# A change to a kernel

A Trainium2 kernel in Tile. Each change is traced through the code before it is run; then its result is given, and at the end why.

## The inputs

From the reference program:

~~~python
D_MODEL = 1024
BATCH = 1
SEQ = 1024
DEPTH = 1
HEAD_DIM = 64
RET_HEADS = 8
ATTN_HEADS = 8
ATTN_KV_HEADS = 2
ATTN_GROUP = ATTN_HEADS // ATTN_KV_HEADS
RET_WIDTH = RET_HEADS * HEAD_DIM
ATTN_WIDTH = ATTN_HEADS * HEAD_DIM
KV_WIDTH = ATTN_KV_HEADS * HEAD_DIM
MIX_WIDTH = RET_WIDTH + ATTN_WIDTH
IN_PROJ_WIDTH = 4 * RET_WIDTH + ATTN_WIDTH + 2 * KV_WIDTH
CHUNK = 128
WINDOW = 128
BLOCK = 128
PLE_DIM = 256
FFN_HIDDEN = ((8 * D_MODEL + 767) // 768) * 256
ALPHA = (2.0 * DEPTH) ** 0.25
BETA = (8.0 * DEPTH) ** -0.25
LN_EPS = 1e-5
GN_EPS = 1e-5
NEG_INF = -1e30
kernel_name = "hybrid_retention_swa_deepnorm_encoder"
_drawn_inputs = setup_inputs
def setup_inputs(seed: int = 0) -> dict:
    key = jax.random.key(seed)
    ks = jax.random.split(key, 18)
    nrm = lambda k, shape, scale: jax.random.normal(k, shape, jnp.float32) * scale
    base_log2 = -5.0 - jnp.arange(RET_HEADS, dtype=jnp.float32)
    return {
        "x": nrm(ks[0], (BATCH, SEQ, D_MODEL), 1.0),
        "p": nrm(ks[1], (DEPTH, BATCH, SEQ, PLE_DIM), 1.0),
        "w_in": nrm(ks[2], (DEPTH, D_MODEL, IN_PROJ_WIDTH), D_MODEL ** -0.5),
        "ret_decay_fwd": base_log2[None] + nrm(ks[3], (DEPTH, RET_HEADS), 0.1),
        "ret_decay_bwd": base_log2[None] + nrm(ks[4], (DEPTH, RET_HEADS), 0.1),
        "ret_gn_gain": 1.0 + nrm(ks[5], (DEPTH, RET_WIDTH), 0.02),
        "attn_sink": nrm(ks[6], (DEPTH, ATTN_HEADS), 0.5),
        "w_out": nrm(ks[7], (DEPTH, MIX_WIDTH, D_MODEL), BETA * MIX_WIDTH ** -0.5),
        "ln1_gain": 1.0 + nrm(ks[8], (DEPTH, D_MODEL), 0.02),
        "ln1_bias": nrm(ks[9], (DEPTH, D_MODEL), 0.02),
        "w_ffn_gate": nrm(ks[10], (DEPTH, D_MODEL, FFN_HIDDEN), D_MODEL ** -0.5),
        "w_ffn_up": nrm(ks[11], (DEPTH, D_MODEL, FFN_HIDDEN), D_MODEL ** -0.5),
        "w_ffn_down": nrm(ks[12], (DEPTH, FFN_HIDDEN, D_MODEL), BETA * FFN_HIDDEN ** -0.5),
        "w_ple_proj": nrm(ks[13], (DEPTH, PLE_DIM, D_MODEL), BETA * PLE_DIM ** -0.5),
        "w_ple_gate": nrm(ks[14], (DEPTH, D_MODEL, D_MODEL), D_MODEL ** -0.5),
        "ln2_gain": 1.0 + nrm(ks[15], (DEPTH, D_MODEL), 0.02),
        "ln2_bias": nrm(ks[16], (DEPTH, D_MODEL), 0.02),
    }
def setup_inputs(seed=0):
    import zlib
    import numpy as np
    out = dict(_drawn_inputs(seed))
    spreads = {}
    factors = {'ret_gn_gain': 8.0,
     'attn_sink': 8.0,
     'ln1_gain': 2.96,
     'ln1_bias': 2.809,
     'ln2_gain': 2.864,
     'ln2_bias': 2.858}
    for name, (base, spread) in spreads.items():
        noise = np.random.default_rng([zlib.crc32(name.encode()), seed]).standard_normal(out[name].shape)
        drawn = base * np.exp(spread * noise) if base else spread * noise
        out[name] = __import__('jax').numpy.asarray(drawn.astype(out[name].dtype))
    for name, factor in factors.items():
        out[name] = (out[name] * factor).astype(out[name].dtype)
    return out
~~~

## The kernel

This version passes the check below. Parts that the changes do not touch are left out, as marked.

~~~python
import concourse.bass as bass
import concourse.tile as tile
from concourse import mybir
F32 = mybir.dt.float32
F32R = mybir.dt.float32r
AF = mybir.ActivationFunctionType
ALU = mybir.AluOpType
AX = mybir.AxisListType
PSUM = bass.MemoryType.PSUM
P = 128
S = 1024
D = 1024
KT = D // P
NT = S // P
HF = 512
NPAIR = 4
HID = 2816
NHID = HID // P
ALPHA = 2.0 ** 0.25
EPS = 1e-5
NKT = 3 * P
WARM = 7
NSC = 2
C_ID, C_DP, C_DN = 0, 128, 256
C_QF, C_QB, C_BASE = 384, 512, 640
C_KF, C_KB, C_MH, C_TWO, C_BD = 1024, 1025, 1026, 1027, 1028
C_W = 1030
C_MF, C_MB = 1030, 1158
def layer(tc, xT, xn, w_first, w_mt, w_out, w_pg, w_pe, pT, w_gu, w_dn,
# ... lines 30 to 34 left out
        def __getattr__(self, name):
            f = getattr(nc.vector, name)
            def g(*args, **kw):
                ins = f(*args, **kw)
                behind_dve[0] = ins.ins.name
                return ins
            return g
    dve = Vector()
    behind_act = [None, False]
    class Scalar:
        def activation(self, *args, **kw):
            ins = nc.scalar.activation(*args, **kw)
            if behind_act[1] and behind_act[0]:
                tc.add_manual_dep(ins.ins, behind_act[0], mybir.DependencyInfo(
                    mybir.DependencyClass.NoSync, mybir.DependencyReason.DATA), reason="order")
            behind_act[0] = ins.ins.name
            return ins
        def dma_start(self, *args, **kw):
            return nc.scalar.dma_start(*args, **kw)
    act = Scalar()
    def in_order(f):
        def g(*args):
            behind_act[1] = True
            f(*args)
            behind_act[1] = False
        return g
# ... lines 61 to 63 left out
    cp = ent(tc.tile_pool(name="cp", bufs=1))
    ps = ent(tc.tile_pool(name="ps", bufs=2, space=PSUM))
    cstack = ent(contextlib.ExitStack())
    big = cstack.enter_context(tc.tile_pool(name="big", bufs=1))
    wp = cstack.enter_context(tc.tile_pool(name="wp", bufs=4))
    dr = ent(tc.tile_pool(name="dr", bufs=1, space=bass.MemoryType.DRAM))
    zd = dr.tile([NT, P, D], F32, name="zd")
    ad = dr.tile([NHID // 2, 4, P, 2, HF], F32, name="ad")
    ud = dr.tile([18, P, S], F32, name="ud")
    ed = dr.tile([NT, P, D], F32, name="ed")
    gd = dr.tile([8, P, 2, HF], F32, name="gd")
    wsd = {p: dr.tile([2, P, D], F32, name=f"ws{p}") for p in (5, 6, 7, 3)}
    uid = [0]
    def nm(s):
        uid[0] += 1
        return f"{s}{uid[0]}"
    def bank(tag, shape=(P, HF)):
        return ps.tile(list(shape), F32, tag=tag, bufs=NB[tag], name=nm("b" + tag))
    NB = {"mm": 2, "s": 2, "t": 2, "o": 2}
    ring = [t for k in range(4) for t in NB if k < NB[t]]
    rot = [0]
    def anybank(shape=(P, HF)):
        rot[0] += 1
        return bank(ring[rot[0] % 8], shape)
    def split(raw, hi, lo):
        act.activation(hi, raw, AF.Copy)
        dve.tensor_tensor(lo, raw, hi.bitcast(F32), ALU.subtract)
    def mm3(o, lh, ll, rh, rl, start, stop):
        pe.matmul(o, lh, rh, start=start, stop=False)
        pe.matmul(o, lh, rl, start=False, stop=False)
        pe.matmul(o, ll, rh, start=False, stop=stop)
    last = {}
    def cmm(key, *args, **kw):
        ins = pe.matmul(*args, **kw)
        if key in last:
            tc.add_manual_dep(ins.ins, last[key], mybir.DependencyInfo(
                mybir.DependencyClass.NoSync, mybir.DependencyReason.DATA), reason="accumulation order")
        last[key] = ins.ins.name
    def rawt(w):
        return wp.tile([P, w], F32, tag="raw", bufs=2, name=nm("raw"))
    def unit2(src, pl=None, tag="w"):
        load, ts = unit2_parts(src, pl, tag)
        load()
        for f in ts[1]:
            f()
        return ts[0]
    def unit2_parts(src, pl=None, tag="w"):
        hold, ts = {}, []
        def load():
            hold["r"] = rawt(2 * HF)
            sp.dma_start(hold["r"], src)
        def cut(i):
            t = (pl or wp).tile([P, 2, HF], F32R, tag=tag, bufs=4, name=nm("w"))
            split(hold["r"][:, i * HF:(i + 1) * HF], t[:, 0, :], t[:, 1, :])
            ts.append(t)
        return load, (ts, [lambda: cut(0), lambda: cut(1)])
    def big16(shape=(P, 2, 2, S)):
        return big.tile(list(shape), F32R, tag="H", bufs=4, name=nm("H"))
    kstack = cstack.enter_context(contextlib.ExitStack())
    kpool = kstack.enter_context(tc.tile_pool(name="kp", bufs=1, reuse_waits="tile"))
    def kt_(tag, bufs, shape=(P, S), dt=F32R):
        return kpool.tile(list(shape), dt, tag=tag, bufs=bufs, name=nm(tag))
    tstack = cstack.enter_context(contextlib.ExitStack())
    tpool = tstack.enter_context(tc.tile_pool(name="tp", bufs=1, reuse_waits="tile"))
    def tt(shape, tag, bufs=None, dt=F32):
        return tpool.tile(list(shape), dt, tag=tag, bufs=bufs, name=nm(tag))
    hs = [slice(h * HF, (h + 1) * HF) for h in range(2)]
    def atile(shape=(P, S), dt=F32):
        return big.tile(list(shape), dt, tag="A", bufs=8, name=nm("A"))
    A = [atile() for _ in range(8)]
    xs, st, wf = [], {}, []
    cst = cp.tile([P, C_W], F32, name="cst")
    masks = cp.tile([P, 2, P], mybir.dt.bfloat16, name="masks")
    ident = cst[:, C_ID:C_ID + P]
    skb = cp.tile([P, 8], F32, name="skb")
    gn = cp.tile([P, 4], F32, name="gn")
    rr = cp.tile([P, 24], F32, name="rr")
    lt = cp.tile([P, 4, 24], F32, name="lt")
    lg = cp.tile([P, 24], F32, name="lg")
    kd = cp.tile([P, 2, 8], F32, name="kd")
    cd = cp.tile([P, 8], F32, name="cd")
    mraw = tt([P, 2, P], "mraw", 1)
    def consts_in():
        sp.dma_start(cst, consts[:, 0:C_W])
        sp.dma_start(mraw, consts[:, C_MF:C_MF + 2 * P].rearrange("p (a b) -> p a b", a=2))
        sp.dma_start(skb, sink.partition_broadcast(P))
        sp.dma_start(gn, gng)
        sp.dma_start(rr[:, 0:16], dec_b.partition_broadcast(P))
        for h in range(2):
            sp.dma_start(rr[64 * h:64 * h + 64, 16:24], dec_c[h].partition_broadcast(64))
    def tables():
        t_, u_, d_, m_ = (lt[:, i, :] for i in range(4))
        pool.tensor_copy(masks, mraw)
        pool.tensor_tensor(t_, cst[:, C_TWO:C_TWO + 1].to_broadcast([P, 24]), rr, ALU.pow)
# ... lines 158 to 173 left out
    TX = {n: tt([P, 2, 4, HF], f"T{n}", dt=F32R) for n in (4, 3)}
    TX[2] = [kt_("k", 4, (P, 2, HF)) for _ in range(4)]
    TX[1] = [kt_(*t, (P, 2, HF)) for t in (("q", 3), ("q", 3), ("q", 3), ("v", 1))]
    def tx(n, e, c):
        return TX[n][c][:, e, :] if n in (1, 2) else TX[n][:, e, c, :]
    def x_sums(c):
        x00, x01, x10, x11 = (A[c + 4 * i][:, hs[j]] for i in range(2) for j in range(2))
        dve.tensor_tensor(x00, x00, x10, ALU.subtract)
        dve.tensor_tensor(x01, x01, x00, ALU.subtract)
        pool.tensor_tensor(x10, x10, x01, ALU.subtract)
        pool.tensor_tensor(x11, x11, x01, ALU.subtract)
    def x_put(c):
        for n, i, j in ((2, 0, 1), (1, 1, 0), (3, 0, 0), (4, 1, 1)):
            split(A[c + 4 * i][:, hs[j]], tx(n, 0, c), tx(n, 1, c))
    def right(p, kt):
        if p < 4:
            i, j = {1: (0, 1), 2: (1, 1), 3: (1, 0)}[p]
            return [xs[4 * i + kt][:, e, hs[j]] for e in range(2)]
        return [tx({4: 4, 5: 1, 6: 2, 7: 3}[p], e, kt) for e in range(2)]
    late = []
    slots = [0]
    def op_tile():
        slots[0] += 1
        if (slots[0] - 1) % 6 < 2:
            return tt([P, 2, HF], "u", 2, F32R)
        return wp.tile([P, 2, HF], F32R, tag="w", bufs=4, name=nm("w"))
    class Proj:
        def __init__(self, n, tiles):
            self.n, self.tiles = n, tiles
            self.out = []
            self.raw, self.ops, self.bank, self.s = {}, {}, {}, {}
        def load(self):
            for i in range(2):
                r = rawt(2 * HF) if self.n % 2 == 0 else tt([P, 2 * HF], "rw", 2)
                sp.dma_start(r, w_mt[self.tiles[i][0]])
                for j in range(2):
                    self.raw[i, j] = r[:, hs[j]]
        def sums(self):
            a = self.raw
            s1, s0, s2, s3 = (tt([P, HF], "ss", 6) for _ in range(4))
            pool.tensor_tensor(s1, a[1, 0], a[1, 1], ALU.add)
            pool.tensor_tensor(s0, s1, a[0, 0], ALU.subtract)
            pool.tensor_tensor(s2, a[1, 0], a[0, 0], ALU.subtract)
            pool.tensor_tensor(s3, a[0, 1], s0, ALU.subtract)
            self.s = {5: s1, 6: s0, 7: s2, 3: s3}
        def prep(self, p):
            if p == (2 if self.n < 2 else 1):
                self.sums()
            src = self.s[p] if p in self.s else self.raw[{1: (0, 0), 2: (0, 1), 4: (1, 1)}[p]]
            t = self.ops[p] = op_tile()
            split(src, t[:, 0, :], t[:, 1, :])
        def mm(self, p):
            g = {1: 0, 2: 0, 6: 1, 7: 1, 4: 1, 5: 2, 3: 2}[p]
            first = p in (1, 6, 5)
            if first:
                self.bank[g] = anybank()
            b, w = self.bank[g], self.ops[p]
            for kt in range(4):
                c = slice(kt * P, (kt + 1) * P)
                rh, rl = right(p, kt)
                mm3c(b, w[:, 0, c], w[:, 1, c], rh, rl, first and kt == 0, kt == 3)
        def post(self, p, k):
            X, Y, Z = (self.bank.get(g) for g in range(3))
# ... lines 237 to 255 left out
        def finish(self, i, k):
            idx, kind = self.tiles[i]
            t = self.out[i]
            if kind != "keep":
                late.append((k + 2, lambda: sp.dma_start(ud[idx], t)))
    def mm3c(o, lh, ll, rh, rl, start, stop):
        pe.matmul(o, lh, rh, start=start, stop=False, skip_group_check=True)
        pe.matmul(o, lh, rl, start=False, stop=False, skip_group_check=True)
        pe.matmul(o, ll, rh, start=False, stop=stop, skip_group_check=True)
    AVI, RKI, RQI, AQI, RGI, RVI = 0, (None, 1, 4, 7), (None, 2, 5, 8), (None, 3, 6, 9), (10, 11, 12, 13), (14, 15, 16, 17)
    S_ = "store"
# ... lines 267 to 269 left out
    NPJ = len(projs)
# ... lines 271 to 276 left out
    def pahead(upto):
        while pdone[0] < min(upto, len(punits)):
            pr, p = punits[pdone[0]]
            pr.prep(p)
            if p == 7 and pr.n and pr.n + 1 < len(projs):
                projs[pr.n + 1].load()
            pdone[0] += 1
    def slope(i, g):
        return 2.0 ** -(i + 4 * g + 1)
    def conv_q(i, raw, qs, cs=None, gs=(0, 1)):
        for c in cs or [slice(0, S)]:
            for g in gs:
                sc_ = 0.125 / slope(i, g)
                a = slice(64 * g, 64 * g + 64)
                z = slice(64 * (1 - g), 64 * (1 - g) + 64)
                act.activation(qs[g][a, c], raw[a, c], AF.Copy, scale=sc_)
                dve.scalar_tensor_tensor(qs[g][z, c], raw[a, c], sc_, qs[g][a, c].bitcast(F32), ALU.mult, ALU.subtract)
        return qs
    k1, kz, q0 = [], [], []
    def keys(c):
        if not k1:
            k1.extend(kt_("k", 4) for _ in range(2))
            kz.extend(kt_("k", 4) for _ in range(2))
            for g in range(2):
                pool.memset(kz[g][64 * (1 - g):64 * (1 - g) + 64, :].bitcast(F32), 0.0)
        for g in range(2):
            a = slice(64 * g, 64 * g + 64)
            z = slice(64 * (1 - g), 64 * (1 - g) + 64)
            act.activation(k1[g][a, c], first[1][a, c], AF.Copy)
            dve.tensor_tensor(kz[g][a, c], first[1][a, c], k1[g][a, c].bitcast(F32), ALU.subtract)
            act.activation(k1[g][z, c], first[1][a, c], AF.Copy)
    def queries(c):
        if not q0:
            q0.extend(kt_("q", 3) for _ in range(2))
        conv_q(0, first[0], q0, [c])
    ET = mybir.EngineType
    with tc.manual_schedule(engines={ET.PE, ET.DVE, ET.Activation, ET.Pool, ET.SP}):
# ... lines 314 to 320 left out
        for kt in range(KT):
# ... lines 322 to 325 left out
            if kt == 0:
# ... lines 327 to 331 left out
                def first_w(j):
                    wt_ = wp.tile([P, 2, HF], F32R, tag="w", bufs=4, name=nm("w"))
                    wr = w0[:, j * HF:(j + 1) * HF]
                    dve.tensor_copy(wt_[:, 0, :], wr)
                    dve.tensor_tensor(wt_[:, 1, :], wr, wt_[:, 0, :].bitcast(F32), ALU.subtract)
                    return wt_
                wf = [first_w(0)]
            else:
# ... lines 340 to 343 left out
                if kt % 2 == 0:
                    wf = []
                    for i in range(2):
                        t = wp.tile([P, 2, HF], F32R, tag="w", bufs=4, name=nm("w"))
# ... lines 348 to 390 left out
    bpool = bp.enter_context(tc.tile_pool(name="bp", bufs=1, reuse_waits="tile"))
    def bt(shape, tag, bufs=None, dt=F32):
        return bpool.tile(list(shape), dt, tag=tag, bufs=bufs, name=nm(tag))
    pairs = [[first[2], first[3], q0]]
    wsums = {}
    def wsum(chain, q, n):
        if n == 0:
            wsums[chain, q] = atile()
        t = wsums[chain, q]
        x = {"a": ((1, 0), (1, 1), 5), "b": ((1, 0), (0, 0), 7, (1, 1), 6, (0, 1), 3)}[chain][n]
        if type(x) is int:
            pool.dma_start(wsd[x][q], t)
        elif n == 0:
            pool.dma_start(t, w_pg[x[0], 2 * x[1] + q])
        else:
            pool.dma_start(t, w_pg[x[0], 2 * x[1] + q], accum_op=ALU.add)
    queue = []
    def take(k):
        for _ in range(min(k, len(queue))):
            queue.pop(0)()
# ... lines 411 to 413 left out
        def step(h, kt):
            if kt == 0:
                hold["b"] = bank("mm")
            b, w = hold["b"], ws_[kt // 4]
            c = slice((kt % 4) * P, (kt % 4 + 1) * P)
            sl = slice(h * HF, (h + 1) * HF)
            mm3(b, w[:, 0, c], w[:, 1, c], xs[kt][:, 0, sl], xs[kt][:, 1, sl], kt == 0, kt == KT - 1)
            if kt == KT - 1:
                evac(b, h)
        return [load] + cuts, [lambda h=h, kt=kt: step(h, kt) for h in range(2) for kt in range(KT)]
    def enqueue(tiles):
        def both(f, g):
            f()
            g()
# ... lines 428 to 437 left out
    def turned(src, dst):
        def half(h):
            tb = bank("t", (P, 4, P))
            for j in range(4):
                n = 4 * h + j
                pe.transpose(tb[:, j, :], src[:, n * P:(n + 1) * P], ident)
            act.activation(dst[:, 4 * h:4 * h + 4, :], tb, AF.Copy)
        return half
# ... lines 446 to 448 left out
    def rv_load(i):
        if i == 0:
            src = projs[-1].out[1]
        else:
            src = rawt(S)
            sp.dma_start(src, ud[RVI[i]])
        rvs[i] = bt([P, NT, P], "rv", 1)
        return turned(src, rvs[i])
    def load_pair(i):
        r = rawt(S)
        sp.dma_start(r, ud[AQI[i]])
        qs = [kt_("q", 3) for _ in range(2)]
        pairs.append([None, None, qs])
        return lambda g: in_order(conv_q)(i, r, qs, None, (g,))
    def load_rkq(i):
        for j, x in enumerate((RKI, RQI)):
            pairs[i][j] = bt([P, S], "rkq", 3)
            sp.dma_start(pairs[i][j], ud[x[i]])
    class Retention:
# ... lines 468 to 485 left out
        def keys(self, q):
            i = self.i
            tb = bank("t", (P, 2, P))
            for j in range(2):
                n = 2 * q + j
                pe.transpose(tb[:, j, :], self.rk[:, n * P:(n + 1) * P], ident)
            kdec = self.kdec[q] = bt([P, 2, 2, P], "kdec")
            dve.tensor_tensor(kdec, tb.unsqueeze(1).to_broadcast([P, 2, 2, P]),
                              self.kx.unsqueeze(2).to_broadcast([P, 2, 2, P]), ALU.mult)
# ... lines 495 to 507 left out
        def scan(self):
            i, A = self.i, self.A
            for n in range(1, 7):
                dve.scalar_tensor_tensor(A[0][:, n, :], A[0][:, n - 1, :], cd[:, i:i + 1], A[0][:, n, :],
                                         ALU.mult, ALU.add)
                k = 6 - n
                dve.scalar_tensor_tensor(A[1][:, k, :], A[1][:, k + 1, :], cd[:, 4 + i:5 + i], A[1][:, k, :],
                                         ALU.mult, ALU.add)
# ... lines 516 to 526 left out
            for d in range(2):
                dve.tensor_tensor(qq[:, d], self.rq[:, hh * HF:(hh + 1) * HF].rearrange("p (n c) -> p n c", n=4),
                                  self.qd[:, d, :].unsqueeze(1).to_broadcast([P, 4, P]), ALU.mult)
        def out(self, hh, js):
            i = self.i
            if js[0] == 0:
                self.o = bank("o", (P, 4, P))
            o, pt, qq = self.o, self.pt[hh], self.qq[hh]
            for j in js:
                n = 4 * hh + j
                cr = [(qq[:, d, j, :], self.A[d][:, (n - 1, n)[d], :]) for d in range(2) if n != (0, 7)[d]]
                def inner(h, start, stop):
                    e = slice(64 * h, 64 * h + 64)
                    pe.matmul(o[:, j, e], pt[:, h, j, :], self.rv[:, n, 64 * h:64 * h + 64],
                              start=start, stop=stop)
                if len(cr) == 2:
                    pe.matmul(o[:, j, :], *cr[0], start=True, stop=False)
                    inner(0, False, False)
                    inner(1, False, False)
                    pe.matmul(o[:, j, :], *cr[1], start=False, stop=True)
                else:
                    for h in range(2):
                        e = slice(64 * h, 64 * h + 64)
                        pe.matmul(o[:, j, e], cr[0][0], cr[0][1][:, e], start=True, stop=False)
                        inner(h, False, True)
        def norm(self, hh):
            o = self.o
            og = o.rearrange("p n (h e) -> p (n h) e", h=2)
            sm = bt([P, 3, 8], "sm", 2)
            dve.tensor_reduce(sm[:, 0, :], og, AX.X, ALU.add, negate=True)
            ym = self.ym[hh] = bt([P, 8, 64], "ym", 2)
            dve.scalar_tensor_tensor(ym, sm[:, 0, :].unsqueeze(2).to_broadcast([P, 8, 64]), 1.0 / 64, og,
                                     ALU.mult, ALU.add)
            sq = bt([P, 8, 64], "sq", 1)
            act.activation(sq, ym, AF.Square)
            dve.tensor_reduce(sm[:, 1, :], sq, AX.X, ALU.add)
            dve.tensor_scalar(sm[:, 1, :], sm[:, 1, :], 1.0 / 64, EPS, ALU.mult, ALU.add)
            self.sm = sm
        def power(self):
            sm = self.sm
            pool.tensor_tensor(sm[:, 2, :], sm[:, 1, :], cst[:, C_MH:C_MH + 1].to_broadcast([P, 8]), ALU.pow)
        def scale(self, hh):
            sm, ym, prev = self.sm, self.ym[hh], behind_dve[0]
            ins = dve.tensor_tensor(ym, ym, sm[:, 2, :].unsqueeze(2).to_broadcast([P, 8, 64]), ALU.mult)
            tc.add_manual_dep(ins.ins, prev, mybir.DependencyInfo(
                mybir.DependencyClass.NoSync, mybir.DependencyReason.DATA), reason="order")
        def turn(self, hh):
            ymf = self.ym[hh].rearrange("p (n h) e -> p n (h e)", h=2)
            tb = bank("t", (P, 4, P))
            for j in range(4):
                pe.transpose(tb[:, j, :], ymf[:, j, :], ident)
            act.activation(self.y[:, hh * HF:(hh + 1) * HF].rearrange("p (n c) -> p n c", n=4), tb, AF.Copy,
                           scale=gn[:, self.i:self.i + 1])
    def span(n):
        return max(n - 1, 0), min(n + 2, NT)
    class Attention:
        def __init__(self, i, y):
            self.i, self.y = i, y
            self.st, self.sc, self.pt, self.o = {}, {}, {}, {}
        def scores(self, n):
            i, qs = self.i, pairs[self.i][2]
            hh, j = divmod(n, 4)
            if j == 0:
                self.st[hh] = bt([P, 4, 4, 2], "st", 2)
            st_ = self.st[hh]
            lo, hi = span(n)
            nk = (hi - lo) * P
            tc0 = C_BASE + (lo - n + 1) * P
            qc = slice(n * P, (n + 1) * P)
            sc = self.sc[n] = bt([P, 2, NKT + 4], "sc", NSC)
            pool.tensor_copy(sc[:, :, nk:nk + 1], skb[:, 2 * i:2 * i + 2].unsqueeze(2))
            for g in range(2):
                b = bank("s")
                pe.matmul(b[:, :nk], qs[g][:, qc], k1[g][:, lo * P:hi * P], start=True, stop=False)
                pe.matmul(b[:, :nk], qs[g][:, qc], kz[g][:, lo * P:hi * P], start=False, stop=True)
                dve.tensor_tensor_reduce(sc[:, g, :nk], cst[:, tc0:tc0 + nk], b[:, :nk], -slope(i, g),
                                         skb[:, 2 * i + g:2 * i + g + 1], ALU.add, ALU.min, st_[:, 0, j, g:g + 1])
            for g in range(2):
                act.activation(sc[:, g, :nk + 1], sc[:, g, :nk + 1], AF.Exp, bias=st_[:, 0, j, g:g + 1], scale=-1.0,
                               accum_out=st_[:, 2, j, g:g + 1])
            dve.reciprocal(st_[:, 3, j, :], st_[:, 2, j, :])
            for g in range(2):
                act.activation(sc[:, g, :nk], sc[:, g, :nk], AF.Copy, scale=st_[:, 3, j, g:g + 1])
        def turn(self, n):
            lo, hi = span(n)
            self.pt[n] = []
            for g in range(2):
                tb = bank("t", (P, 4, P))
                for kb in range(hi - lo):
                    pe.transpose(tb[:, kb, :], self.sc[n][:, g, kb * P:(kb + 1) * P], ident)
                p_ = bt([P, 3, P], "ptr", 4)
                if g:
                    act.activation(p_[:, :hi - lo, :], tb[:, :hi - lo, :], AF.Copy)
                else:
                    dve.tensor_copy(p_[:, :hi - lo, :], tb[:, :hi - lo, :])
                self.pt[n].append(p_)
        def values(self, n):
            hh, j = divmod(n, 4)
            lo, hi = span(n)
            if j == 0:
                self.o[hh] = bank("o", (P, 4, P))
            for kb in range(hi - lo):
                for g in range(2):
                    pe.matmul(self.o[hh][64 * g:64 * g + 64, j, :], av[:, lo + kb, 64 * g:64 * g + 64],
                              self.pt[n][g][:, kb, :], start=kb == 0, stop=kb == hi - lo - 1)
            if j == 3:
                act.activation(self.half(hh), self.o[hh], AF.Copy)
        def half(self, hh):
            return self.y[:, hh * HF:(hh + 1) * HF].rearrange("p (n c) -> p n c", n=4)
    ys = []
    def spill(idx):
        def f(b, h):
            e = bt([P, HF], "es", 2)
            act.activation(e, b, AF.Copy)
            sp.dma_start(ud[idx][:, hs[h]], e)
        return mtile(idx, f)
    def gate(i):
        def f(b, h):
            e = bt([P, HF], "es", 2)
            act.activation(e, b, AF.Silu)
            dve.tensor_tensor(ys[2 * i][:, hs[h]], ys[2 * i][:, hs[h]], e, ALU.mult)
        return mtile(RGI[i], f)
    def embedding():
        hold = {}
        wpe, ps = [], {}
        prs = {}
        def fetch(t):
            if t < NT:
                prs[t] = bt([P, 2 * P], "pr", 2)
                sp.dma_start(prs[t], pT[t])
        def prep(t):
            if t < NT:
                ps[t] = bt([P, 2, 2 * P], "p", 2, F32R)
                split(prs[t], ps[t][:, 0, :], ps[t][:, 1, :])
        raw = {}
        def load(h):
            raw[h] = rawt(2 * HF)
            sp.dma_start(raw[h], w_pe[h])
            fetch(h)
        def cut(h, q):
            wpe.append(atile((P, 2, HF), F32R))
            split(raw[h][:, hs[q]], wpe[-1][:, 0, :], wpe[-1][:, 1, :])
        def step(t, h, q):
            if q == 0:
                hold["b"] = bank("mm")
            b, pt = hold["b"], ps[t]
            c = slice(q * P, (q + 1) * P)
            w = wpe[2 * h + q]
            mm3(b, pt[:, 0, c], pt[:, 1, c], w[:, 0, :], w[:, 1, :], q == 0, q == 1)
            if q:
                e = bt([P, HF], "es", 2)
                act.activation(e, b, AF.Copy)
                sp.dma_start(ed[t][:, hs[h]], e)
                if h:
                    in_order(prep)(t + 2)
                    fetch(t + 4)
        def begin(t):
            prep(t)
            fetch(t + 2)
        return ([lambda h=h: load(h) for h in range(2)] + [lambda h=h, q=q: cut(h, q) for h in range(2) for q in range(2)]
                + [lambda: begin(0), lambda: begin(1)],
                [lambda t=t, h=h, q=q: step(t, h, q) for t in range(NT) for h in range(2) for q in range(2)])
    def run(steps, total):
        shares = steps.count(None)
        done = n = 0
        for f in steps:
            if f is F:
                n += 1
                take(total * n // shares - done)
                done = total * n // shares
            else:
                f[0](*f[1:])
    F = None
    with tc.manual_schedule(engines={ET.PE, ET.Pool, ET.SP}):
        enqueue([spill(AQI[2]), embedding(), spill(AQI[3]), spill(RKI[3]), spill(RQI[3])] + [gate(i) for i in range(4)])
        turn_rv = rv_load(0)
        for i in range(NPAIR):
            X0, X1 = ((X(0), X(1)) if i else ((av_turn, 0), (av_turn, 1)))
            ys.extend([atile(), atile()])
            r = Retention(i, ys[2 * i])
            a = Attention(i, ys[2 * i + 1])
            sco, trn, val = (lambda n: (a.scores, n)), (lambda n: (a.turn, n)), (lambda n: (a.values, n))
            K, C, N, M = (lambda q: (r.keys, q)), (lambda q: (r.kv, q)), (lambda q: (r.norm, q)), (lambda q: (r.scale, q))
            W = (r.power,)
            Q, X = (lambda q: (r.scores, q)), (lambda q: (r.turn, q))
            Y = lambda hh, k: (r.out, hh, (2 * k, 2 * k + 1))
            hold = {}
            more = ((lambda: hold.update(q=load_pair(i + 1)),), (lambda: hold.update(t=rv_load(i + 1)),),
                    (lambda: load_rkq(i + 1),)) if i < 3 else ((lambda: None,),) * 3
            cq = [(lambda g=g: hold["q"](g),) if i < 3 else (lambda: None,) for g in range(2)]
            none = (lambda: None,)
            at = ({4: ("a00", "b00"), 6: ("a01", "b01"), 7: ("a02", "b02"), 9: ("a10", "b03"), 10: ("a11",), 11: ("b04",), 12: ("a12", "b05")},
                  {1: ("b06",), 2: ("b10",), 3: ("b11",), 5: ("b12",), 7: ("b13",), 9: ("b14",), 10: ("b15",), 12: ("b16",)})[i - 1] if i in (1, 2) else {}
            def ws(n):
                for x in at.get(n, ()):
                    wsum(x[0], int(x[1]), int(x[2]))
            nt = [(lambda h=h: hold["t"](h),) if i < 3 else none for h in range(2)]
            if i == 0:
                first_steps = [K(0), Q(0), F, (turn_rv, 0), F, C(0), (turn_rv, 1), F, X0, K(1), F]
            else:
                first_steps = [*val_last, M_last, K(0), X0, F, C(0), Q(0), K(1), F]
            steps = first_steps + [
                C(1), K(2), X1, sco(0), F, C(2), K(3), sco(1), F, C(3), (r.scan,), trn(0), sco(2), F, trn(1), sco(3), F,
                val(0), val(1), trn(2), sco(4), F, Y(0, 0), Y(0, 1), N(0), trn(3), sco(5), F,
                val(2), val(3), W, trn(4), sco(6), F, M(0), more[0], trn(5), sco(7), F,
                Q(1), val(4), val(5), more[1], trn(6), F, Y(1, 0), Y(1, 1), N(1), more[2], cq[0], trn(7), F,
                nt[0], nt[1], W, cq[1], F]
            ends = [k for k, f in enumerate(steps) if f is None]
            for n in sorted(at, reverse=True):
                steps.insert(ends[n], (ws, n))
            run(steps, 36)
            val_last, M_last = (val(6), val(7)), M(1)
        run([*val_last, M_last, F, X(0), F, X(1), F, F], 16)
    bp.close()
    kstack.close()
    cpool = cstack.enter_context(tc.tile_pool(name="cpool", bufs=1, reuse_waits="tile"))
    def ct(shape, tag, bufs=None, dt=F32):
        return cpool.tile(list(shape), dt, tag=tag, bufs=bufs, name=nm(tag))
    order = [0, 1, 2, 3, 4, 5, 7, 6]
    yT = []
    for n, k in enumerate(order):
        if n % 2 == 0:
            yp = big16()
        t = yp[:, :, n % 2, :]
        split(ys[k], t[:, 0, :], t[:, 1, :])
        yT.append(t)
    def load_ln(k):
        r = []
        for j in range(2):
            g = ct([P, D], "ln", 2)
            sp.dma_start(g, lnp[2 * k + j].partition_broadcast(P))
            r.append(g)
        return r
    accs, stts = [], []
    def load_x(t):
        if t == 2 or t >= 4:
            r = ct([P, 2, HF], "sg", 1)
            xr = [r[:, h] for h in range(2)]
        else:
            r = rawt(D)
            xr = [r[:, h * HF:(h + 1) * HF] for h in range(2)]
        for h in range(2):
            sp.dma_start(xr[h], xn[t, h])
        return xr
    def zpart(t, h, b, xr):
        dve.scalar_tensor_tensor(accs[t][:, h * HF:(h + 1) * HF], xr[h], ALPHA, b, ALU.mult, ALU.add)
        ln_stats(t, h)
    def ln_stats(t, h):
        dve.bn_stats(stts[t][:, 6 * h:6 * h + 6], accs[t][:, h * HF:(h + 1) * HF])
    def ln_rstd(t, parts=None):
        stt = stts[t]
        dve.bn_aggr(stt[:, 12:14], stt[:, 0:12] if parts is None else parts)
        dve.tensor_scalar(stt[:, 14:15], stt[:, 13:14], EPS, None, ALU.add)
        pool.tensor_tensor(stt[:, 15:16], stt[:, 14:15], cst[:, C_MH:C_MH + 1], ALU.pow)
    def ln1_apply(t):
        stt = stts[t]
        ln_rstd(t)
        dve.scalar_tensor_tensor(accs[t], accs[t], stt[:, 12:13], ln1[0], ALU.subtract, ALU.mult)
        dve.scalar_tensor_tensor(accs[t], accs[t], stt[:, 15:16], ln1[1], ALU.mult, ALU.add)
    HB = {}
    def hslot(i, j, tag):
        HB[i, j] = ct([P, 2, 4, HF], tag, dt=F32R)
    def turn_h(t, tags="to"):
        bb = [bank(tags[q], (P, 4, P)) for q in range(2)]
        for q in range(2):
            for j in range(4):
                k = 4 * q + j
                pe.transpose(bb[q][:, j, :], accs[t][:, k * P:(k + 1) * P], ident)
        return bb
    def put_h(i, j, t, b):
        tt = slice((t % 4) * P, (t % 4 + 1) * P)
        hh = HB[i, j]
        act.activation(hh[:, 0, :, tt], b, AF.Copy)
        dve.tensor_tensor(hh[:, 1, :, tt], b, hh[:, 0, :, tt].bitcast(F32), ALU.subtract)
    def keep_h(t, e=sp):
        act.activation(accs[t], accs[t], AF.Copy, scale=ALPHA)
        e.dma_start(zd[t], accs[t])
    def to_hT(t):
        bb = turn_h(t)
        for q in range(2):
            put_h(q, 0, t, bb[q])
        keep_h(t)
    ORDER = (1, 2, 6, 7, 5, 4, 3)
    wblk = lambda h, i: w_pg[h, 2 * i:2 * i + 2]
    PG, raws = {}, {}
    def pg_load(p):
        src = wsd[p] if p in wsd else wblk(*{1: (0, 0), 2: (0, 1), 4: (1, 1)}[p])
        raws[p] = [rawt(2 * HF) for _ in range(2)]
        for q in range(2):
            sp.dma_start(raws[p][q], src[q])
    def pg_split(p):
        k = ORDER.index(p)
        PG[p] = [wp.tile([P, 2, HF], F32R, tag="w", bufs=4, name=nm("w")) if k % 2 == 0 else ct([P, 2, HF], "u", 4, F32R)
                 for _ in range(4)]
        for n, t in enumerate(PG[p]):
            x = raws[p][n // 2][:, hs[n % 2]]
            act.activation(t[:, 0, :], x, AF.Copy)
            (pool if n % 2 and p in (2, 6) else dve).tensor_tensor(t[:, 1, :], x, t[:, 0, :].bitcast(F32), ALU.subtract)
    wo = []
    for kt in range(4):
        wo.append(unit2(w_out[kt], *((wp, "w") if kt < 2 else (cpool, "u"))))
    for kt in range(4):
        if kt % 2 == 0:
            wbig = ct([P, 2, 2, 2, HF], ("h0a", "h0b")[kt // 2], dt=F32R)
        r = rawt(2 * HF)
        sp.dma_start(r, w_out[4 + kt])
        for j in range(2):
            split(r[:, j * HF:(j + 1) * HF], wbig[:, kt % 2, j, 0, :], wbig[:, kt % 2, j, 1, :])
        wo.append([wbig[:, kt % 2, j] for j in range(2)])
    def outp(b, t, h, kt):
        c = slice(t * P, (t + 1) * P)
        w = wo[kt][h]
        mm3(b, yT[kt][:, 0, c], yT[kt][:, 1, c], w[:, 0, :], w[:, 1, :], kt == 0, kt == KT - 1)
    def new_acc():
        accs.append(big.tile([P, D], F32, tag="A", bufs=8, name=nm("acc")))
        stts.append(ct([P, 16], "stt", 8))
    bs = {(t, h): bank(ring[2 * t + h]) for t in range(4) for h in range(2)}
    for kt in range(KT):
        for t in range(4):
            for h in range(2):
                outp(bs[t, h], t, h, kt)
    ln1 = load_ln(0)
    for t in range(4):
        new_acc()
        xr = load_x(t)
        for h in range(2):
            zpart(t, h, bs[t, h], xr)
    hslot(0, 0, "h2")
    hslot(1, 0, "h3")
    for t in range(4, NT):
        new_acc()
        bb = [bank(k) for k in ("mm", "s")]
        for kt in range(KT):
            for h in range(2):
                outp(bb[h], t, h, kt)
            if kt == 3:
                ln1_apply(t - 4)
                to_hT(t - 4)
        xr = load_x(t)
        for h in range(2):
            zpart(t, h, bb[h], xr)
        if t > 4:
            ln1_apply(t - 1)
    pg_load(1)
    pg_split(1)
    pg_load(2)
    ln1_apply(NT - 1)
    hslot(1, 1, "h0a")
    TT, X = {}, {}
    cols = lambda t: slice((t % 4) * P, (t % 4 + 1) * P)
    hi = lambda i, j, t: HB[i, j][:, 0, :, cols(t)].bitcast(F32)
    lo = lambda i, j, t: HB[i, j][:, 1, :, cols(t)].bitcast(F32)
    lnt = []
    def put(n, x, t, e=None):
        h, l = (TT[n][:, q, :, cols(t)] for q in range(2))
        act.activation(h, x, AF.Copy)
        (e or dve).tensor_tensor(l, x, h.bitcast(F32), ALU.subtract)
    def to_T(t):
        b0, b1 = turn_h(t)
        x1, x3 = (sarena[0][:, 2 * (t - 4) + q, :].rearrange("p (n c) -> p n c", n=4) for q in range(2))
        if t % 2 == 0:
            lnt.append(ct([P, 2, 4, P], "sg", 1) if t < 6 else ct([P, 2, 4, P], "ln", 2))
        x2 = lnt[-1][:, t % 2]
        X[t] = x1, x2, x3
        act.activation(x3, b0, AF.Copy)
        h = HB[1, 1][:, 0, :, cols(t)]
        act.activation(h, b1, AF.Copy, scale=-1.0)
        dve.tensor_tensor(x1, b0, hi(0, 0, t), ALU.subtract)
        dve.tensor_tensor(x1, x1, lo(0, 0, t), ALU.subtract)
        dve.tensor_tensor(x2, b1, x1, ALU.subtract)
        dve.scalar_tensor_tensor(HB[1, 1][:, 1, :, cols(t)], b1, -1.0, h.bitcast(F32), ALU.mult, ALU.subtract)
        dve.tensor_tensor(x3, x3, b1, ALU.subtract)
    def t2(t):
        put(2, X[t][1], t)
        keep_h(t, act)
    def t3(t):
        put(3, X[t][2], t)
    def t1(t):
        put(1, X[t][0], t)
    def t4s(t):
        x = X[t][1]
        pool.tensor_tensor(x, hi(1, 0, t), x, ALU.subtract)
        pool.tensor_tensor(x, x, lo(1, 0, t), ALU.add)
    def t4(t):
        put(4, X[t][1], t)
    LEFT = {1: lambda: HB[0, 0], 2: lambda: HB[1, 0], 3: lambda: HB[1, 1], 4: lambda: TT[4], 5: lambda: TT[1],
            6: lambda: TT[2], 7: lambda: TT[3]}
    def prod(p, bs, start, stop, post, side=()):
        n = ORDER.index(p)
        if n + 1 < len(ORDER):
            pg_split(ORDER[n + 1])
        w, L = PG[p], LEFT[p]()
        for k in range(4):
            c = slice(k * P, (k + 1) * P)
            for kt in range(4):
                mm3c(bs[k], L[:, 0, kt, c], L[:, 1, kt, c], w[kt][:, 0, :], w[kt][:, 1, :],
                     start and kt == 0, stop and kt == 3)
            post(k)
            if k == 1 and n + 2 < len(ORDER):
                pg_load(ORDER[n + 2])
            if k < len(side):
                for f in side[k]:
                    f()
    def quad():
        ts = [atile((P, 2, HF)) for _ in range(2)]
        return [ts[k // 2][:, k % 2, :] for k in range(4)] + ts
    EMB = [(0, 0), (2, 0), (4, 1), (6, 1), (0, 1), (2, 1), (4, 0), (6, 0)]
    parts = {}
    def rows(x, t, h):
        return x[t:t + 2, :, hs[h]].rearrange("t p c -> p t c")
    def keep_gate(t, h, g):
        act.dma_start(gd[EMB.index((t, h))], g)
    def embed_load(n):
        parts[n] = ct([P, 2, HF], "pe", 1), ct([P, 2, HF], "sg", 1)
        sp.dma_start(parts[n][0], gd[n])
        sp.dma_start(parts[n][1], rows(ed, *EMB[n]))
    def embed(n):
        g, e = parts[n]
        dve.tensor_tensor(g, g, e, ALU.mult)
        pool.dma_start(rows(zd, *EMB[n]), g, accum_op=ALU.add)
    def ple(ahead):
        def banks(ts):
            return [bank(t) for t in ts]
        MS, TO = ("mm", "s", "mm", "s"), ("t", "o", "t", "o")
# ... lines 951 to 954 left out
        def gate(r, left, right, op, sc_, t, h):
            def post(k):
                dve.tensor_tensor(r[k], right[k], left[k], op)
                if k % 2:
                    act.activation(r[4 + k // 2], r[4 + k // 2], AF.Sigmoid, scale=sc_)
                    keep_gate(t + k - 1, h, r[4 + k // 2])
            return post
        def plus(r, left, right):
            return lambda k: dve.tensor_tensor(r[k], right[k], left[k], ALU.subtract)
        def c00(k):
            act.activation(g[k], b1[k], AF.Sigmoid)
            if k % 2:
                keep_gate(k - 1, 0, g[4 + k // 2])
        L = lambda f, *ts: [lambda t=t: f(t) for t in ts]
# ... lines 969 to 988 left out
    def pair_tile():
        return big.tile([P, 2, HF], F32, tag="A", bufs=8, name=nm("ev"))
    stores = []
    class Pair:
        def __init__(self, n):
            self.n = n
            self.raw, self.ops, self.bank, self.ev, self.s = {}, {}, {}, {}, {}
        def load(self, m):
            for i in range(2):
                r = rawt(2 * HF) if i == 0 else ct([P, D], "ln", 2)
                sp.dma_start(r, w_gu[2 * self.n + i, m])
                for j in range(2):
                    self.raw[m, i, j] = r[:, j * HF:(j + 1) * HF]
        def s_sums(self, m, part=(1, 0, 2, 3)):
            a = lambda i, j: self.raw[m, i, j]
            s = self.s[m] = [sarena[0][:, 4 * m + q, :] for q in range(4)]
            for n in part:
                if n == 1:
                    pool.tensor_tensor(s[1], a(1, 0), a(1, 1), ALU.add)
                elif n == 0:
                    pool.tensor_tensor(s[0], s[1], a(0, 0), ALU.subtract)
                elif n == 2:
                    pool.tensor_tensor(s[2], a(1, 0), a(0, 0), ALU.subtract)
                else:
                    pool.tensor_tensor(s[3], s[0], a(0, 1), ALU.subtract)
        def prep(self, p, m, k):
            src = {1: lambda: self.raw[m, 0, 0], 2: lambda: self.raw[m, 0, 1], 4: lambda: self.raw[m, 1, 1],
                   5: lambda: self.s[m][1], 6: lambda: self.s[m][0], 7: lambda: self.s[m][2],
                   3: lambda: self.s[m][3]}[p]()
            t = wp.tile([P, 2, HF], F32R, tag="w", bufs=4, name=nm("w")) if k % 2 == 0 and k > 3 else ct([P, 2, HF], "u", 4, F32R)
            split(src, t[:, 0, :], t[:, 1, :])
            self.ops[p, m] = t
        def mm(self, p, m):
            g = {1: 0, 2: 0, 6: 1, 7: 1, 4: 1, 5: 2, 3: 2}[p]
            first = p in (1, 6, 5)
            if first:
                self.bank[g, m] = bank(ptags[(3 * self.n + g) % 4])
            b, w, r = self.bank[g, m], self.ops[p, m], LEFT[p]()
            for kt in range(4):
                c = slice(kt * P, (kt + 1) * P)
                mm3c(b, w[:, 0, c], w[:, 1, c], r[:, 0, kt, :], r[:, 1, kt, :], first and kt == 0, kt == 3)
        def finish(self, name, m):
            c = self.ev[name]
            if m == 0:
                act.activation(c[:, 0, :], c[:, 0, :], AF.Silu)
            else:
                pool.tensor_tensor(c[:, 1, :], c[:, 0, :], c[:, 1, :], ALU.mult)
        def asum(self, dst, left, right, op):
            pool.tensor_tensor(self.ev[dst][:, 0, :], left, right, op)
        def post(self, p, m, k):
            ev, X, Y, Z = self.ev, self.bank.get((0, m)), self.bank.get((1, m)), self.bank.get((2, m))
            def get(name):
                if m == 0:
                    ev[name] = pair_tile()
                return ev[name][:, m, :]
            def add(name, left, right):
                dve.tensor_tensor(get(name), ev[left][:, m, :], right, ALU.add)
# ... lines 1046 to 1078 left out
    NP = NHID // 2
    gunits = []
    pairs2 = [Pair(n) for n in range(NP)]
    def g_unit(n, p, m, k):
        pr = pairs2[n]
        def prep():
            if p == 1 and n:
                pr.load(m)
            pr.prep(p, m, k)
            if p == 1:
                if n:
                    pr.s_sums(m)
        return prep, lambda: pr.mm(p, m), lambda: pr.post(p, m, k)
# ... lines 1092 to 1095 left out
    SEG = [list(range(0, 5)), list(range(5, NP))]
    AIN = {1: (3, 1), 2: (1, 1), 3: (1, 0), 4: (0, 1), 5: (2, 0), 6: (0, 0), 7: (3, 0)}
    rings = {"op": [], "a": [], "chain": [], "b": []}
    turn = {k: 0 for k in rings}
    def slot(ring):
        r = rings[ring]
        turn[ring] += 1
        return r[(turn[ring] - 1) % len(r)]
    def arena(ring, t, n):
        rings[ring] += [t[:, k] for k in range(n)]
    def arenas_a():
        arena("a", rawt(2 * HF).rearrange("p (a b) -> p a b", a=2), 2)
        arena("a", rawt(2 * HF).rearrange("p (a b) -> p a b", a=2), 2)
        for _ in range(2):
            arena("a", ct([P, 2, HF], "ln", 2), 2)
    def op_arena(t, n=4):
        arena("op", t, n)
    def b_w(n, i, j):
        return w_dn[2 * n + 2 - i][:, (j - 1) * HF:j * HF]
    blk, dops = {}, {}
    def bload(key, ring, n, i, j):
        t = blk[key] = slot(ring)
        sp.dma_start(t, b_w(n, i, j))
        return t
    def badd(t, n, i, j):
        pool.dma_start(t, b_w(n, i, j), accum_op=ALU.add)
# ... lines 1122 to 1139 left out
    def dprep(p, n):
        ops = []
        for x in (blk["A", p, n], blk["T", n] if p in (1, 5, 6, 4) else blk["B", p, n]):
            t = slot("op")
            split(x, t[:, 0, :], t[:, 1, :])
            ops.append(t)
        dops[p, n] = ops
    dbank, behind = {}, []
    def dmm(p, n, k, ts, first, stop):
        a, b = dops[p, n]
        for t in ts:
            c = slice(t * P, (t + 1) * P)
            mm3c(dbank[k][t], a[:, 0, c], a[:, 1, c], b[:, 0, :], b[:, 1, :], first, stop)
    accd, R, later = [], [], []
    def load_acc():
        accd.append(big.tile([P, D], F32, tag="A", bufs=8, name=nm("acc")))
        sp.dma_start(accd[-1], zd[len(accd) - 1])
    def pop():
        for f in later.pop(0):
            f()
    def half(t, h):
        return accd[t][:, hs[h]]
    def addto(t, h, b, op=ALU.add, done=False):
        dve.tensor_tensor(half(t, h), half(t, h), b, op)
        if done:
            pending.append((t, h))
    LAST = 3
    pending = []
    def take_stats():
        while pending:
            t, h = pending.pop(0)
            dve.bn_stats(stts[t][:, 6 * h:6 * h + 6], half(t, h))
    def var(t):
        stt = stts[t]
        dve.bn_aggr(stt[:, 12:14], stt[:, 0:12])
        if t > 3:
            dve.tensor_scalar(stt[:, 12:13], stt[:, 12:13], -1.0, None, ALU.mult)
    def rstd(t):
        stt = stts[t]
        dve.tensor_scalar(stt[:, 14:15], stt[:, 13:14], EPS, None, ALU.add)
        pool.tensor_tensor(stt[:, 15:16], stt[:, 14:15], cst[:, C_MH:C_MH + 1], ALU.pow)
    def center(t):
        for h in range(2):
            x = half(t, h)
            dve.scalar_tensor_tensor(x, x, stts[t][:, 12:13], ln2[0][:, hs[h]], ALU.subtract, ALU.mult)
    def scale(t):
        for h in range(2):
            x = half(t, h)
            if h and t < LAST:
                act.activation(x, x, AF.Copy, scale=stts[t][:, 15:16])
                pool.tensor_tensor(x, x, ln2[1][:, hs[h]], ALU.add)
            else:
                dve.scalar_tensor_tensor(x, x, stts[t][:, 15:16], ln2[1][:, hs[h]], ALU.mult, ALU.add)
            sp.dma_start(out[t][:, hs[h]], x)
    def ln2_steps(t):
        x, stt = accd[t], stts[t]
        def first():
            rstd(t)
            pool.tensor_tensor(stt[:, 11:12], stt[:, 15:16], stt[:, 12:13], ALU.mult)
        def second():
            act.activation(x, x, AF.Identity, bias=stt[:, 11:12], scale=stt[:, 15:16])
        def third():
            (dve if t < 6 else pool).tensor_tensor(x, x, ln2[0], ALU.mult)
            pool.dma_start(x, ln2[1], accum_op=ALU.add)
        return first, second, third, lambda: sp.dma_start(out[t], x)
    def tail(products):
        bs = dbank[len(SEG) - 1, GRP[4]]
        for t in range(4):
            products(t)
            addto(t, 0, bs[t], done=True)
            take_stats()
            var(t)
            rstd(t)
            center(t)
            scale(t)
            if t < 2:
                outs.pop(0)()
    outs = []
    GRP = {1: 0, 2: 0, 5: 1, 3: 1, 6: 2, 7: 2, 4: 2}
    def dpost(p, s, t):
        last = s == len(SEG) - 1
        b = dbank[s, GRP[p]][t]
        if p == 1:
            if s == 0:
                if t % 2 == 0:
                    R.append([wp.tile([P, 2, HF], F32, tag="w", bufs=4, name=nm("R")) for _ in range(2)])
# ... lines 1226 to 1264 left out
        def mm(n):
            if first and n == grp[0]:
                tg = sets[which[k]]
                dbank[k] = [bank(tg[t // 2]) for t in range(4)]
            if not last:
                dmm(p, n, k, range(4), first and n == grp[0], n == grp[-1])
            elif n == grp[-1]:
                def products(t):
                    for q in grp:
                        dmm(p, q, k, [t], False, q == n)
                tail(products)
        def post(n):
            if n == grp[-1] and not last:
                for t in range(4):
                    dpost(p, s, t)
                if (p, s) == seq[-2]:
                    for f in behind:
                        f()
# ... lines 1283 to 1286 left out
    NG, ND = len(gunits), len(dunits)
    ln2 = []
    done = [0, 0, 0]
    def ahead(what, upto):
        units = gunits if what == 2 else dunits
        while done[what] < min(upto, len(units)):
            units[done[what]][what % 2]()
            done[what] += 1
    def load_ln2():
        for j in range(2):
            g = ct([P, D], "u", 4)
            sp.dma_start(g, lnp[2 + j].partition_broadcast(P))
            ln2.append(g)
# ... lines 1300 to 1313 left out
    with tc.manual_schedule(engines={ET.PE, ET.DVE, ET.Activation, ET.Pool, ET.SP}):
        ple(ahead)
        for k in range(NG):
# ... lines 1317 to 1334 left out
            if j == -4:
                op_arena(big16((P, 4, 2, HF)))
                arena("b", big.tile([P, 8, HF], F32, tag="H", bufs=4, name=nm("H")), 8)
# ... lines 1338 to 1367 left out
def kernel(**inputs):
# ... lines 1369 to 1373 left out
    RQ, RK, RV, RG, AQ, AK, AV = 0, 512, 1024, 1536, 2048, 2560, 2688
    def cols(c, n=P):
        return w[:, c:c + n]
    def aqt(i):
        return np.concatenate([cols(AQ + 64 * i, 64), cols(AQ + 64 * (4 + i), 64)], axis=1)
    def mt(m):
        return m.reshape(KT, P, P).transpose(1, 0, 2).reshape(P, KT * P)
# ... lines 1381 to 1414 left out
    for k, v in arrays.items():
        v = np.ascontiguousarray(v)
        feed["in_" + k] = v
        args[k] = nc.dram_tensor("in_" + k, v.shape, mybir.dt.from_np(v.dtype), kind="ExternalInput").ap()
    args["out"] = nc.dram_tensor("out_y", (NT, P, D), F32, kind="ExternalOutput").ap()
# ... lines 1420 to 1424 left out
~~~

## The check

Each version is built for the chip and then run in the instruction-level simulator with its race detector on. The run must end, and the outputs must be finite and agree with the reference within bounds. A version can fail by a data race, a semaphore race, a deadlock, NaN or inf, wrong values, a read of memory that it has not written, or a refusal by the build. The simulator fills memory that was never written with NaN and refuses most reads of bytes that still belong to an earlier tile. Tile gives a tile its slot at its first write; tiles of one tag take their slots in the order in which the code first writes them, while other ready work may be reordered; a deadlock over slots is found when the kernel is built.

## Change 1, to the kernel above

~~~diff
--- before.py
+++ after.py
@@ -724,12 +724,12 @@
             if i == 0:
                 first_steps = [K(0), Q(0), F, (turn_rv, 0), F, C(0), (turn_rv, 1), F, X0, K(1), F]
             else:
-                first_steps = [*val_last, M_last, K(0), X0, F, C(0), Q(0), K(1), F]
+                first_steps = [*val_last, Q(0), M_last, K(0), X0, F, C(0), K(1), F]
             steps = first_steps + [
                 C(1), K(2), X1, sco(0), F, C(2), K(3), sco(1), F, C(3), (r.scan,), trn(0), sco(2), F, trn(1), sco(3), F,
-                val(0), val(1), trn(2), sco(4), F, Y(0, 0), Y(0, 1), N(0), trn(3), sco(5), F,
-                val(2), val(3), W, trn(4), sco(6), F, M(0), more[0], trn(5), sco(7), F,
-                Q(1), val(4), val(5), more[1], trn(6), F, Y(1, 0), Y(1, 1), N(1), more[2], cq[0], trn(7), F,
+                val(0), val(1), trn(2), sco(4), F, Y(0, 0), Y(0, 1), trn(3), sco(5), F,
+                Q(1), val(2), val(3), trn(4), sco(6), F, N(0), more[0], trn(5), sco(7), F,
+                val(4), val(5), W, more[1], trn(6), F, Y(1, 0), Y(1, 1), N(1), M(0), more[2], cq[0], trn(7), F,
                 nt[0], nt[1], W, cq[1], F]
             ends = [k for k, f in enumerate(steps) if f is None]
             for n in sorted(at, reverse=True):
~~~

### Trace

1. The diff has three hunks of order.
 - For i > 0, Q(0) of the new pair moves ahead of `M_last` and K(0). It touches the unprinted `r.scores` and its PSUM bank.
 - N(0) moves from after Y(0,1) to after sco(6), and Q(1) moves up to before val(2). This touches PSUM tag "o" and SBUF tags "sm", "ym" and "sq".
 - The first W moves from after val(3) to after val(5), and M(0) moves from after sco(6) to after N(1). This touches `self.sm`, `self.ym` and tag "sm", bufs 2.

2. Do the `run` shares or the `ends` indices move? The three changed body lines had two F each and keep two each, and `first_steps` for i > 0 keeps two. `ends[n]` therefore names the same step boundaries and 36 stays the total. Where `wsum` is inserted is unaffected in count. Closed.

3. Does Q(0) before K(0) lose an input? `self.rq` and `self.rk` come from `pairs[i]`, filled by `load_rkq(i)` in the previous pair's more[2]. Both that and the `Retention(i, ...)` constructor run before `steps` is played. The bodies of `scores` and `__init__` are partly left out, so whether Q(0) needs anything that K(0) makes is not visible. The printed `keys` sets only `self.kdec[q]`, which is named for the key-decay product. No fault is shown here.

4. Does Q(1), moved up, collide with a reader of hh = 0 products? `out(0, ...)` reads `self.pt[0]` and `self.qq[0]` in Y(0,0) and Y(0,1), which are still traced before Q(1). `out(1, ...)` comes after Q(1). The dictionaries are keyed by hh, so neither overwrites the other's name. Closed for the printed part.

5. Does the delayed N(0) read a bank that has been handed on? `norm` reads `o = self.o`, set in `out` when `js[0] == 0`. Y(0,0) sets it for hh = 0, and Y(1,0) replaces it later. N(0) at its new place, after sco(6), is before Y(1,0), so it still sees the hh = 0 tile. Tag "o" has two banks: val(0) takes one for attention hh = 0 and Y(0,0) takes the other. val(4) follows N(0), and `values(4)` takes an "o" bank, released by val(3)'s evacuation `act.activation(self.half(hh), self.o[hh], AF.Copy)` or by N(0)'s reads. Y(1,0) then takes the other, and N(0) is traced ahead of it. No cycle appears.

6. Which `sm` does each W and M use? `norm` allocates `sm = bt([P, 3, 8], "sm", 2)`, writes rows 0 and 1, and ends with `self.sm = sm`. `power` writes `sm[:, 2, :]` of `self.sm`. `scale` takes `sm, ym, prev = self.sm, self.ym[hh], behind_dve[0]`: ym is keyed by hh, but sm is not.

7. The old order for pair 0 was N(0) (sm = a), W (row 2 of a), M(0) (reads a), N(1) (sm = b), W (row 2 of b), M(1) (reads b).
 The new order for pair 0 is N(0) (sm = a), then W (row 2 of a), then N(1) (`self.sm` = b, rows 0 and 1 written), then M(0). M(0) multiplies `self.ym[0]` by `sm[:, 2, :]` of b. The next W, which writes row 2 of b, comes only after `nt[0], nt[1]`.

8. Could row 2 of b have been written some other way? Between N(1) and M(0) nothing else touches b: the three DVE instructions on it write rows 0 and 1 only (`sm[:, 0, :]`, and `sm[:, 1, :]` twice). Could the late W be ordered ahead of M(0)? Tile derives dependences from the order of the code, where the read comes first, so W waits for the read as a write after it. In pair 0, b is the second "sm" tile of two slots, at its first use. Its row 2 therefore holds either bytes never written or those of an earlier pool's tile, since `bpool` comes after other pools. A schedule cannot change this, because the binding is made in Python when M(0) is traced.

9. Middle and last trips: in pairs 1 to 3, b reuses the slot of the previous pair's b, whose row 2 holds an old power result. The new tile still has not written it, so the bytes belong to an earlier tile. Pair 3 has the same N(1), M(0), W. M(1) as `M_last` reads b after the second W and is sound. The a row computed by the first W is never read.

10. The operands' shapes, engines and dtypes are unchanged, and no buffer grows, so no refusal over space or legality follows. `add_manual_dep` in `scale` points M(0) at an earlier DVE instruction, which gives no cycle.

11. The fault is certain on every schedule: in pair 0, M(0) reads row 2 of the second `sm` before anything writes it. It is met as a read of unwritten bytes or bytes left from another tile, ahead of any comparison of values. The forecast is a failure on that read.

Verdict before the run: it reads memory that it has not written, or goes out of bounds (chance of passing: 2 in 100).

### Result

The version read memory that it had not written, or went out of bounds.

~~~text
RuntimeError: Attempt to read data for sbuf tensor sm291_1785 (id: 221) accessed memory that's potentially conflicting with
  - u134_1003 (line 129, 
~~~

## Trying a fix

Steps 7 and 8 found this fault. The message's `sm291_1785` (id: 221) is likely pair 0's second "sm" tile, read by M(0) at row 2; `u134_1003` is the earlier tile still owning those bytes. Its line 129 belongs to that tile, and the message is cut there.

~~~diff
--- before.py
+++ after.py
@@ -730,5 +730,5 @@
                 val(0), val(1), trn(2), sco(4), F, Y(0, 0), Y(0, 1), trn(3), sco(5), F,
                 Q(1), val(2), val(3), trn(4), sco(6), F, N(0), more[0], trn(5), sco(7), F,
-                val(4), val(5), W, more[1], trn(6), F, Y(1, 0), Y(1, 1), N(1), M(0), more[2], cq[0], trn(7), F,
+                val(4), val(5), W, more[1], trn(6), F, Y(1, 0), Y(1, 1), M(0), N(1), more[2], cq[0], trn(7), F,
                 nt[0], nt[1], W, cq[1], F]
             ends = [k for k, f in enumerate(steps) if f is None]
~~~

M(0) now runs while `self.sm` is still the tile of N(0), whose row 2 the first W wrote; N(1) rebinds it afterwards, and the second W serves `M_last`. The later N(0), W and M(0) and earlier Q(0) and Q(1) stay. No tile or buffer count changes. The remaining risk is an order need inside the left-out lines of `r.scores`, which the first fault could have hidden. Chance of passing: 88 in 100.

The patched version passed the check.

The run confirms that the patched order passes the check; it was not run on a chip. The patch cures the fault: `M(0)` reads the tile whose row 2 the first `W` wrote. It gives up the change's order of `N(1)` ahead of `M(0)` and keeps its other moves. Holding the `sm` tile per `hh` in `norm`, and reading it so in `power` and `scale`, would be another place to mend; no run tested that.

## Why change 1 failed

The rule is the checker's: most reads of bytes that still belong to an earlier tile are refused, and this one was. That `M(0)` is bound to the newest `sm` comes from the code. Before the change the order `N(0)`, `W`, `M(0)`, `N(1)` kept each `scale` between its own half's `power` and the next rebinding. On a chip (not run) `ym[0]` would be multiplied by leftover bytes: by the code, wrong values.

The trace in hindsight. Steps 6 to 8 decided it, and they hold.

Step 1 is false at "The diff has three hunks of order": one hunk was printed, with two altered places.

Step 8 left open "bytes never written or those of an earlier pool's tile"; the message settles the second. Step 3 rested on left-out lines; the patched version keeps the early `Q(0)` and `Q(1)`, which settles that doubt for the check. The trace named no second fault, and the run of the patched version showed none.

To carry over. When the steps of two halves are reordered, list for each attribute that is rebound per half and not keyed by it, such as `self.sm`, the last rebinding before every read. Then check that this rebinding belongs to the same half as the read, and that the row that is read has been written in that tile before the read. A row written for the other half would give wrong values without any read of unwritten bytes.
